# A change to a kernel

A Trainium2 kernel in raw Bass. Each change is traced through the code before it is run; then its result is given, and at the end why.

## The inputs

From the reference program:

~~~python
D_MODEL = 1024
BATCH = 1
SEQ = 256
DEPTH = 2
N_A_LAYERS = DEPTH // 2
N_B_LAYERS = DEPTH - N_A_LAYERS
EPS = 1e-6
D_FF = 2816
FFN_RES = 0.5
HGRN_HEADS = 8
HGRN_EXPAND = 128
HGRN_F_DIM = HGRN_HEADS * HGRN_EXPAND
HGRN_V_HEAD = D_MODEL // HGRN_HEADS
HGRN_CHUNK = 64
HGRN_IN_DIM = 2 * HGRN_F_DIM + 2 * D_MODEL
DIFF_HEADS = 8
DIFF_HEAD_DIM = D_MODEL // (2 * DIFF_HEADS)
DIFF_V_DIM = 2 * DIFF_HEAD_DIM
DIFF_Q_DIM = 2 * DIFF_HEADS * DIFF_HEAD_DIM
DIFF_KV_DIM = 2 * DIFF_HEADS * DIFF_HEAD_DIM + DIFF_HEADS * DIFF_V_DIM
Q_BLOCK = 128
N_BUCKETS = 32
MAX_DISTANCE = 128
kernel_name = "yoco_hgrn2_diffattn_macaron"
_drawn_inputs = setup_inputs
def setup_inputs(seed: int = 0) -> dict:
    key = jax.random.key(seed)
    ks = jax.random.split(key, 16)
    f32 = jnp.float32
    def nrm(k, shape, fan_in):
        return jax.random.normal(k, shape, f32) * fan_in ** -0.5
    def gain(k, shape):
        return 1.0 + 0.02 * jax.random.normal(k, shape, f32)
    return {
        "x": jax.random.normal(ks[0], (BATCH, SEQ, D_MODEL), f32),
        "norm_w": gain(ks[1], (DEPTH, 3, D_MODEL)),
        "ffn_w_in": nrm(ks[2], (DEPTH, 2, D_MODEL, 2 * D_FF), D_MODEL),
        "ffn_w_out": nrm(ks[3], (DEPTH, 2, D_FF, D_MODEL), D_FF),
        "hgrn_w_in": nrm(ks[4], (N_A_LAYERS, D_MODEL, HGRN_IN_DIM), D_MODEL),
        "hgrn_lower_bounds": 0.1 * jax.random.normal(ks[5], (DEPTH, HGRN_F_DIM), f32),
        "hgrn_gnorm_w": gain(ks[6], (N_A_LAYERS, HGRN_V_HEAD)),
        "hgrn_w_out": nrm(ks[7], (N_A_LAYERS, D_MODEL, D_MODEL), D_MODEL),
        "kv_norm_w": gain(ks[8], (D_MODEL,)),
        "w_kv": nrm(ks[9], (D_MODEL, DIFF_KV_DIM), D_MODEL),
        "rel_bias": 0.5 * jax.random.normal(ks[10], (N_BUCKETS, DIFF_HEADS), f32),
        "diff_w_q": nrm(ks[11], (N_B_LAYERS, D_MODEL, DIFF_Q_DIM), D_MODEL),
        "diff_lambda": 0.1 * jax.random.normal(ks[12], (N_B_LAYERS, 4, DIFF_HEAD_DIM), f32),
        "diff_subln_w": gain(ks[13], (N_B_LAYERS, DIFF_V_DIM)),
        "diff_w_out": nrm(ks[14], (N_B_LAYERS, D_MODEL, D_MODEL), D_MODEL),
        "final_norm_w": gain(ks[15], (D_MODEL,)),
    }
def setup_inputs(seed=0):
    import zlib
    import numpy as np
    out = dict(_drawn_inputs(seed))
    spreads = {}
    factors = {'hgrn_lower_bounds': 6.85,
     'hgrn_gnorm_w': 4.164,
     'kv_norm_w': 4.4,
     'diff_subln_w': 5.939,
     'final_norm_w': 2.862}
    for name, (base, spread) in spreads.items():
        noise = np.random.default_rng([zlib.crc32(name.encode()), seed]).standard_normal(out[name].shape)
        drawn = base * np.exp(spread * noise) if base else spread * noise
        out[name] = __import__('jax').numpy.asarray(drawn.astype(out[name].dtype))
    for name, factor in factors.items():
        out[name] = (out[name] * factor).astype(out[name].dtype)
    return out
~~~

## The kernel

This version passes the check below. Parts that the changes do not touch are left out, as marked.

~~~python
import math
import concourse.bass as bass
import numpy as np
from concourse import mybir
from concourse.alu_op_type import AluOpType as ALU
F32 = mybir.dt.float32
F32R = mybir.dt.float32r
U32 = mybir.dt.uint32
ACT = mybir.ActivationFunctionType
AX_X = mybir.AxisListType.X
ds = bass.ds
P = 128
EPS = 1e-6
MASKED = -3.0e38
CHUNK = 64
N_BUCKETS = 32
MAX_DISTANCE = 128
RING = 4
LOTS = 8
def shape_constants(T):
    ident = np.eye(P, dtype=np.float32)
    m, c = np.arange(P)[:, None], np.arange(P)[None, :]
# ... lines 23 to 33 left out
def trunk(nc, x, norm_w, ffn_w_in, ffn_w_out, hgrn_w_in, hgrn_lower_bounds, hgrn_gnorm_w,
          hgrn_w_out, kv_norm_w, w_kv, rel_bias, diff_w_q, diff_lambda, diff_subln_w,
          diff_w_out, final_norm_w, c_ident, c_causal, c_resets, c_onehot, out):
    _, T, D = x.shape
    F = ffn_w_out.shape[2]
    H = rel_bias.shape[1]
    KD, KF, TB = D // P, F // P, T // P
    NP_IN = F // 256
    NP_OUT = D // 256
    HP = H // 2
    DH = diff_lambda.shape[2]
    LAMBDA_INIT = 0.8 - 0.6 * math.exp(-0.3 * 1)
    assert T == 256 and D == 1024 and KF == 22 and H == 8 and DH == 64
    WHOLE = [(0, 4), (4, 4)]
    QUARTERS = [(0, [(0, 3), (3, 3)]), (6, [(0, 3), (3, 2)]),
                (11, [(0, 3), (3, 3)]), (17, [(0, 3), (3, 2)])]
    FFN_SLABS = 2 * NP_IN + 4 * NP_OUT
    S_FFN1 = 0
    S_HGRN = S_FFN1 + FFN_SLABS
    S_HOUT = S_HGRN + 4 * HP
    S_FFN2 = S_HOUT + NP_OUT
    S_KV = S_FFN2 + FFN_SLABS
    S_FFN3 = S_KV + 8
    S_DIFF = S_FFN3 + FFN_SLABS
    S_DOUT = S_DIFF + 4
    S_FFN4 = S_DOUT + NP_OUT
    S_END = S_FFN4 + FFN_SLABS
    FFNS = [(S_FFN1, 0), (S_FFN2, 1), (S_FFN3, 2), (S_FFN4, 3)]
    W_NORM = {0: 0, 1: KD, 2: 2 * KD, 3: 3 * KD, 4: 4 * KD, 5: 5 * KD, 6: 7 * KD}
    W_KV = 6 * KD
    W_LB = 8 * KD
    W_GN = 10 * KD
    W_SUB = W_GN + 1
    NCOL = W_SUB + 1
    VECTORS = [(norm_w.rearrange("l s (c p) -> (l s c) p", p=P), 0),
# ... lines 69 to 73 left out
    def place(name, shape, dt, offset=None):
        size = 4 * int(np.prod(shape[1:]))
        where = at[0] if offset is None else offset
        if offset is None:
            at[0] += -(-size // 32) * 32
        return nc.alloc_sbuf_tensor_at(name, list(shape), dt, offset=where), where
# ... lines 80 to 82 left out
    x_hi, _ = place("x_hi", [P, KD, T], F32R)
    x_lo, _ = place("x_lo", [P, KD, T], F32R)
# ... lines 85 to 91 left out
    rstd_b, _ = place("rstd_b", [P, T], F32)
# ... lines 93 to 107 left out
    neg_mx, p_sum, p_rcp, p_rl = (small[:, a:a + 4] for a in (44, 48, 52, 56))
    sub_w = small[:, 60:61]
    AX_, AY_ = at_hhi + 4 * KD * T, at_hlo + 4 * KD * T
    B2 = 4 * 512
    def scratch(name, shape, offset):
        return place(name, shape, F32, offset)[0]
    x_rows = scratch("x_rows", [P, TB, D], at_z)
    vec_rows = scratch("vec_rows", [P, P], at_z + 8192)
    lam_rows = scratch("lam_rows", [P, 4, DH], at_z + 8704)
    onehot = scratch("onehot", [N_BUCKETS, T], at_z + 9728)
    table = scratch("table", [N_BUCKETS, H], at_z + 10752)
# ... lines 119 to 131 left out
    qi, ki, kd, qe = (scratch(n, [P, 2, T], AY_ + j * B2) for j, n in enumerate(("qi", "ki", "kd", "qe")))
    o_sb = scratch("o_sb", [P, TB, 2, P], AY_ + 4 * B2)
    o_sq = scratch("o_sq", [P, TB, 2, P], AY_ + 5 * B2)
    bias = scratch("bias", [P, H, T], at_z)
    q_T = scratch("q_T", [P, 2 * HP, T], at_z + 8192)
    NS = P + T
    sc = scratch("sc", [P, 2, 2, NS], AX_)
# ... lines 139 to 143 left out
    banks = [nc.alloc_psum_tensor(f"bank{b}", [P, 512], F32) for b in range(8)]
    bias_dram = nc.dram_tensor("bias_scratch", [H, T + P], F32, kind="Internal")
    bias_wide = nc.dram_tensor("bias_wide", [P, H * (T + P)], F32, kind="Internal")
    def sem(name):
        return nc.alloc_semaphore(name)
    lot_landed = [sem(f"lot_landed{j}") for j in range(LOTS)]
    hi_split, lo_split, slab_used = sem("hi_split"), sem("lo_split"), sem("slab_used")
# ... lines 151 to 155 left out
    x_turned, vec_turned, cols_ready = sem("x_turned"), sem("vec_turned"), sem("cols_ready")
    brow_done, brow_ready, bias_stored, bias_widened, bias_landed = (
        sem("brow_done"), sem("brow_ready"), sem("bias_stored"), sem("bias_widened"), sem("bias_landed"))
    lb_step, lb_exp, lam_dot, lam_exp, lam_step = (
        sem("lb_step"), sem("lb_exp"), sem("lam_dot"), sem("lam_exp"), sem("lam_step"))
# ... lines 161 to 164 left out
    sumsq_step, stat_done, ms_ready, rstd_ready, diag_ready, rb_done, rb_ready = (
        sem("sumsq_step"), sem("stat_done"), sem("ms_ready"), sem("rstd_ready"), sem("diag_ready"),
        sem("rb_done"), sem("rb_ready"))
    gate_scaled, silu_ready, hid_ready, hidh_ready, hidl_ready = (
        sem("gate_scaled"), sem("silu_ready"), sem("hid_ready"), sem("hidh_ready"), sem("hidl_ready"))
    fr_ready, fsig_ready, f_ready, lg_ready, bc_ready, d_ready, k_ready = (
        sem("fr_ready"), sem("fsig_ready"), sem("f_ready"), sem("lg_ready"), sem("bc_ready"), sem("d_ready"), sem("k_ready"))
    qr_ready, qsig_ready, q_ready = sem("qr_ready"), sem("qsig_ready"), sem("q_ready")
    e_ready, ki_ready, kqi_ready, qe_ready = sem("e_ready"), sem("ki_ready"), sem("kqi_ready"), sem("qe_ready")
    coreA_done, kdr_ready, aT_ready, coreB_done, st_ready = (
        sem("coreA_done"), sem("kdr_ready"), sem("aT_ready"), sem("coreB_done"), sem("st_ready"))
    hv_ready, gsig_ready, hgate_ready = sem("hv_ready"), sem("gsig_ready"), sem("hgate_ready")
    o_done, o_ready, osq_ready, oss_ready, oms_ready, ors_ready, on_step = (
        sem("o_done"), sem("o_ready"), sem("osq_ready"), sem("oss_ready"), sem("oms_ready"), sem("ors_ready"), sem("on_step"))
    oT_done, oh_ready, ol_ready = sem("oT_done"), sem("oh_ready"), sem("ol_ready")
    kv_ready, qT_ready = sem("kv_ready"), sem("qT_ready")
    sc_done, sc_ready, nmx_ready, exp_ready, rcp_ready, rl_ready, pa_ready, pr_ready, pT_done, pT_ready = (
        sem("sc_done"), sem("sc_ready"), sem("nmx_ready"), sem("exp_ready"), sem("rcp_ready"), sem("rl_ready"),
        sem("pa_ready"), sem("pr_ready"), sem("pT_done"), sem("pT_ready"))
    yw_ready, y_turned, y_ready, y_stored = sem("yw_ready"), sem("y_turned"), sem("y_ready"), sem("y_stored")
    def fh(pair):
        return 2 * (pair % 2), 2 * (pair % 2) + 1
    def u_of(head, c):
        j = (c // 2) * 2 + head
        return banks[6 + c % 2][:, j * P:(j + 1) * P]
    def out_bank(m, c):
        return ((0, 1, 2, 3, 5, 6, 4, 7), (0, 1, 2, 3, 4, 6, 5, 7))[m][c]
    def turn_bank(m):
        return banks[(7, 5)[m]]
    block = nc.Block()
    block.__enter__()
    @block.sync
    def _(sp):
        def lot(s, i, b, src):
            m = 2 * s + b
            kc = src.shape[1]
            if m >= LOTS:
                sp.wait_ge(lo_split, m - LOTS + 1 + 8 * i)
            sp.dma_start(raw[:, m % LOTS, 0:kc, :], src).then_inc(lot_landed[m % LOTS], 16)
        def slab(s, i, w, k_first, lots, col):
            for b, (k0, kc) in enumerate(lots):
                lot(s, i, b, w[:, k_first + k0:k_first + k0 + kc, ds(col, 256)])
        def ffn(base, l, j):
            win = ffn_w_in[l, j].rearrange("(k p) n -> p k n", p=P)
            wout = ffn_w_out[l, j].rearrange("(k p) n -> p k n", p=P)
            def pair(s, i, col):
                slab(s, i, win, 0, WHOLE, col)
                slab(s + 1, i, win, 0, WHOLE, col + F)
            start = 0
            if base == 0:
                pair(0, 0, 0)
                slab(2, 0, win, 0, WHOLE, 256)
                sp.dma_start(table[:], rel_bias).then_inc(tab_landed, 16)
                sp.dma_start(onehot[:], c_onehot).then_inc(tab_landed, 16)
                sp.dma_start(lam_rows[:], diff_lambda[0].partition_broadcast(P)).then_inc(lam_landed, 16)
                sp.dma_start(causal[:], c_causal).then_inc(hg_landed, 16)
                sp.dma_start(resets[:], c_resets).then_inc(hg_landed, 16)
                slab(3, 0, win, 0, WHOLE, 256 + F)
                start = 2
            loops = (NP_IN - start) // 2
            with sp.Fori(0, loops) as i:
                pair(base + 2 * start, i, i * 512 + start * 256)
                pair(base + 2 * start + 2, i, i * 512 + (start + 1) * 256)
            if start + 2 * loops < NP_IN:
                pair(base + 2 * NP_IN - 2, 0, (NP_IN - 1) * 256)
            with sp.Fori(0, NP_OUT) as i:
                for q, (k_first, lots) in enumerate(QUARTERS):
                    slab(base + 2 * NP_IN + q, i, wout, k_first, lots, i * 256)
# ... lines 233 to 243 left out
        who = hgrn_w_out[0].rearrange("(k p) n -> p k n", p=P)
        for dp in range(NP_OUT):
            slab(S_HOUT + dp, 0, who, 0, WHOLE, dp * 256)
        ffn(S_FFN2, 0, 1)
        wkv = w_kv.rearrange("(k p) n -> p k n", p=P)
# ... lines 249 to 253 left out
        for j, col in enumerate((0, 512, 256, 768)):
            slab(S_DIFF + j, 0, wq, 0, WHOLE, col)
        wdo = diff_w_out[0].rearrange("(k p) n -> p k n", p=P)
        for dp in range(NP_OUT):
            slab(S_DOUT + dp, 0, wdo, 0, WHOLE, dp * 256)
        ffn(S_FFN4, 1, 1)
        for j in range(4):
# ... lines 261 to 266 left out
    def _(pe):
        mm = nc.tensor.matmul
        def three(o, whi, wlo, xhi, xlo, first, last):
            mm(o, whi, xhi, start=first, stop=False)
            mm(o, whi, xlo, start=False, stop=False)
            return mm(o, wlo, xhi, start=False, stop=last)
        def split_wait(s, i, b):
            pe.wait_ge(lo_split, 2 * s + b + 1 + 8 * i)
        def features(s, i, lots, outs, ahi, alo, k_first=0, first=True, last=True, act=None, middle=None):
            for g in range(2):
                for b, (k0, kc) in enumerate(lots):
                    if g == 0:
                        split_wait(s, i, b)
                    for k in range(k0, k0 + kc):
                        if act is not None and g == 0:
                            pe.wait_ge(act[0], act[1](k_first + k))
                        final = last and k == lots[-1][0] + lots[-1][1] - 1
                        wc = slice(g * P, (g + 1) * P)
                        ins = three(outs[g], w_hi[:, s % RING, k, wc], w_lo[:, s % RING, k, wc],
                                    ahi[:, k_first + k, :], alo[:, k_first + k, :],
                                    first and k == 0, final)
                if g == 0 and middle is not None:
                    ins.then_inc(middle, 1)
            ins.then_inc(slab_used, 1)
        def tokens(s, i, bank, ahi, alo):
            for tb in range(TB):
                for b, (k0, kc) in enumerate(WHOLE):
                    if tb == 0:
                        split_wait(s, i, b)
                    for k in range(k0, k0 + kc):
                        t = slice(tb * P, (tb + 1) * P)
                        o = bank[:, tb * 256:(tb + 1) * 256]
                        mm(o, ahi[:, k, t], w_hi[:, s % RING, k, :], start=k == 0, stop=False)
                        mm(o, alo[:, k, t], w_hi[:, s % RING, k, :], start=False, stop=False)
                        ins = mm(o, ahi[:, k, t], w_lo[:, s % RING, k, :], start=False, stop=k == KD - 1)
            ins.then_inc(slab_used, 1)
        def two(bank):
            return [bank[:, 0:T], bank[:, T:2 * T]]
        def stat(r):
            pe.wait_ge(sumsq_step, 15 * r)
            for tb in range(TB):
                ins = mm(banks[4][:, tb:tb + 1], sumsq[:, tb * P:(tb + 1) * P], ones[:, 0:1],
                         start=True, stop=True)
            ins.then_inc(stat_done, 1)
        def spread(r):
            pe.wait_ge(diag_ready, r + 1)
            mm(banks[5][:, 0:T], ones[:], diag[:], start=True, stop=True).then_inc(rb_done, 1)
        def x_chunk(r):
            return (xl_ready, lambda k: 8 * r + k + 1)
        def ffn(base, f, r_in, r_out, stats):
            def pair(s, i, p, act=None, mid=()):
                g_bank, u_bank = fh(p)
                if p >= 2 or not isinstance(i, int):
                    pe.wait_ge(gate_scaled, NP_IN * f + p - 1 + 2 * i)
                features(s, i, WHOLE, two(banks[g_bank]), x_hi, x_lo, act=act)
                if mid and r_in:
                    stat(r_in)
                elif mid:
                    pe.wait_ge(tab_landed, 32)
                    mm(banks[3][0:H, 0:T], table[:], onehot[:], start=True, stop=True).then_inc(brow_done, 1)
                if p >= 2 or not isinstance(i, int):
                    pe.wait_ge(hid_ready, NP_IN * f + p - 1 + 2 * i)
                features(s + 1, i, WHOLE, two(banks[u_bank]), x_hi, x_lo)
                if mid:
                    spread(r_in)
            pair(base, 0, 0, act=x_chunk(r_in), mid=stats)
            if r_in == 0:
                pe.wait_ge(brow_ready, 1)
            pair(base + 2, 0, 1)
            with pe.Fori(0, 4) as i:
                pair(base + 4, i, 2)
                pair(base + 6, i, 3)
            pair(base + 20, 0, 10)
            sb = base + 2 * NP_IN
            def out_pair(s, i, c, wait):
                if wait:
                    pe.wait_ge(resid_ready, 8 * r_out + c + 1 - 4 + 1 + 2 * i)
                b = [banks[4 + c % 4][:, 0:T], banks[4 + (c + 1) % 4][:, 0:T]]
                for q, (k_first, lots) in enumerate(QUARTERS):
                    pe.wait_ge(hidl_ready, NP_IN * f + (NP_IN if q == 3 else NP_IN - 1))
                    features(s + q, i, lots, b, h_hi, h_lo, k_first=k_first, first=q == 0,
                             last=q == 3, middle=even_done if q == 3 else None)
            out_pair(sb, 0, 0, False)
            out_pair(sb + 4, 0, 2, False)
            out_pair(sb + 8, 0, 4, True)
            out_pair(sb + 12, 0, 6, True)
        def out_part(base, m, dp, g, k0, k1):
            o = banks[out_bank(m, 2 * dp + g)][:, 0:T]
            for k in range(k0, k1):
                if g == 0 and k % 4 == 0:
                    split_wait(base + dp, 0, k // 4)
                if g == 0:
                    pe.wait_ge(ol_ready, HP * m + k // 2 + 1)
                wc = slice(g * P, (g + 1) * P)
                ring = (base + dp) % RING
                ins = three(o, w_hi[:, ring, k, wc], w_lo[:, ring, k, wc], h_hi[:, k, :], h_lo[:, k, :],
                            k == 0, k == KD - 1)
            if k1 == KD:
                ins.then_inc(slab_used if g else even_done, 1)
        def mixer_out(base, m):
            for dp in range(NP_OUT):
                for g in range(2):
                    out_part(base, m, dp, g, KD - 2 if 2 * dp + g < (7, 6)[m] else 0, KD)
        def turn_out(m, p):
            pe.wait_ge(on_step, (2 * (p + 1) if m == 0 else 2 * HP + p + 1))
            for head in range(2):
                for tb in range(TB):
                    ins = nc.tensor.transpose(turn_bank(m)[:, head * T + tb * P:head * T + (tb + 1) * P],
                                              o_sb[:, tb, head, :], ident[:])
            ins.then_inc(oT_done, 1)
        pe.wait_ge(ident_landed, 16)
        for c in range(KD):
# ... lines 379 to 392 left out
        def core_a(i, after=True):
            pe.wait_ge(kqi_ready, i + 1)
            pe.wait_ge(ki_ready, i + 1)
            if after:
                pe.wait_ge(o_ready, i)
            for tb in range(TB):
                for head in range(2):
# ... lines 400 to 407 left out
        def core_b(i):
            pe.wait_ge(kdr_ready, i + 1)
            pe.wait_ge(hv_ready, i + 1)
            for head in range(2):
                for c in range(3):
                    tok = slice(CHUNK * (c % 2), CHUNK * (c % 2) + CHUNK)
                    ins = mm(u_of(head, c), kd_rows[tok, c // 2, head, :],
                             hv[tok, c // 2, head * P:(head + 1) * P], start=True, stop=True)
            ins.then_inc(coreB_done, 1)
        def core_c(i):
# ... lines 418 to 420 left out
            for tb in range(TB):
                for head in range(2):
# ... lines 423 to 425 left out
                    for c in (2 * tb, 2 * tb + 1):
                        if c:
                            rows = slice(CHUNK * (c % 2), CHUNK * (c % 2) + CHUNK)
                            ins = mm(banks[4][rows, lo:lo + P], qe[:, head, c * CHUNK:(c + 1) * CHUNK],
                                     state[:, head, c - 1, :], start=False, stop=True, skip_group_check=tb == 0)
            ins.then_inc(o_done, 1)
        features(S_HGRN, 0, WHOLE, two(banks[0]), x_hi, x_lo, act=x_chunk(1))
        stat(1)
        features(S_HGRN + 1, 0, WHOLE, two(banks[1]), x_hi, x_lo)
        spread(1)
        tokens(S_HGRN + 2, 0, banks[2], x_hi, x_lo)
        tokens(S_HGRN + 3, 0, banks[3], x_hi, x_lo)
        pe.wait_ge(fr_ready, 1)
        features(S_HGRN + 4, 0, WHOLE, two(banks[0]), x_hi, x_lo)
        core_a(0, after=False)
        def head_pair(s, i, n, last):
            pe.wait_ge(qr_ready, i + n)
            features(s + 1, i, WHOLE, two(banks[1]), x_hi, x_lo)
            core_b(i + n - 1)
            tokens(s + 2, i, banks[2], x_hi, x_lo)
            core_c(i + n - 1)
            pe.wait_ge(hgate_ready, i + n)
            tokens(s + 3, i, banks[3], x_hi, x_lo)
            if not last:
                pe.wait_ge(fr_ready, i + n + 1)
                features(s + 4, i, WHOLE, two(banks[0]), x_hi, x_lo)
                turn_out(0, i + n - 1)
                core_a(i + n)
# ... lines 454 to 457 left out
        pe.wait_ge(qr_ready, HP)
        out_part(S_HOUT, 0, 0, 0, 0, KD - 4)
        turn_out(0, last - 1)
        out_part(S_HOUT, 0, 0, 1, 0, KD - 4)
        core_a(last)
        pe.wait_ge(hv_ready, HP)
        out_part(S_HOUT, 0, 1, 0, 0, KD - 4)
        for g in range(2):
            out_part(S_HOUT, 0, 0, g, KD - 4, KD - 2)
        core_b(last)
        out_part(S_HOUT, 0, 1, 0, KD - 4, KD - 2)
        pe.wait_ge(hgate_ready, HP)
        out_part(S_HOUT, 0, 1, 1, 0, KD - 4)
        core_c(last)
        out_part(S_HOUT, 0, 1, 1, KD - 4, KD - 2)
        for g in range(2):
            out_part(S_HOUT, 0, 2, g, 0, KD - 2)
        pe.wait_ge(o_ready, HP)
        out_part(S_HOUT, 0, 3, 0, 0, KD - 2)
        turn_out(0, last)
        mixer_out(S_HOUT, 0)
        ffn(S_FFN2, 1, 2, 3, True)
        for j in range(8):
            if j >= 4:
                pe.wait_ge(kv_ready, j - 3)
            if j < 4:
                features(S_KV + j, 0, WHOLE, two(banks[j % 4]), kx_hi, kx_lo,
                         act=(kxl_ready, lambda k: k + 1) if j == 0 else None)
            else:
                tokens(S_KV + j, 0, banks[j % 4], kx_hi, kx_lo)
            if j == 0:
                stat(3)
            if j == 1:
                spread(3)
        pe.wait_ge(kv_ready, 8)
        ffn(S_FFN3, 2, 3, 4, False)
        def scores(h):
            pe.wait_ge(qT_ready, 2 if h < 4 else 4)
            if h >= 2:
                pe.wait_ge(sc_ready, 4 * (h - 1))
            rows = slice(DH * (h % 2), DH * (h % 2) + DH)
            for m in range(2):
                bank = banks[2 * (h % 2) + m]
                n = m * HP + h // 2
                mm(bank[:, 0:P], q_T[rows, n, 0:P], k_T[rows, n, 0:P], start=True, stop=True)
                ins = mm(bank[:, P:NS], q_T[rows, n, P:T], k_T[rows, n, 0:T], start=True, stop=True)
            ins.then_inc(sc_done, 1)
        def turn_probs(h):
            pe.wait_ge(pr_ready, 2 * (h + 1))
            for j in range(3):
                ins = nc.tensor.transpose(banks[4][:, j * P:(j + 1) * P], pr[:, h % 2, j * P:(j + 1) * P], ident[:])
            ins.then_inc(pT_done, 1)
        def values(h):
            pe.wait_ge(pT_ready, h + 1)
            if h >= 4 and h % 2 == 0:
                pe.wait_ge(o_ready, HP + h // 2 - 1)
            bank = banks[6 + (h // 2) % 2]
            vc = slice(h * P, (h + 1) * P)
            o0, o1 = (bank[:, (2 * tb + h % 2) * P:(2 * tb + h % 2 + 1) * P] for tb in range(2))
            mm(o0, p_T[:, h % 2, 0:P], v_all[:, 0, vc], start=True, stop=True)
            mm(o1, p_T[:, h % 2, P:2 * P], v_all[:, 0, vc], start=True, stop=False)
            ins = mm(o1, p_T[:, h % 2, 2 * P:NS], v_all[:, 1, vc], start=False, stop=True)
            if h % 2:
                ins.then_inc(o_done, 1)
        for j in range(4):
            features(S_DIFF + j, 0, WHOLE, two(banks[j]), x_hi, x_lo,
                     act=x_chunk(4) if j == 0 else None)
            if j == 0:
                stat(4)
            if j == 1:
                spread(4)
            if j == 2:
                scores(0)
        pe.wait_ge(qT_ready, 4)
        scores(1)
        for h in range(H):
            turn_probs(h)
            if h + 2 < H:
                scores(h + 2)
            values(h)
            if h % 2 and h >= 3:
                turn_out(1, h // 2 - 1)
        turn_out(1, HP - 1)
        for dp in range(NP_OUT - 1):
            for g in range(2):
                out_part(S_DOUT, 1, dp, g, 0, KD - 2)
        mixer_out(S_DOUT, 1)
        ffn(S_FFN4, 3, 5, 6, True)
        for c in range(KD):
            pe.wait_ge(yw_ready, c + 1)
            for tb in range(TB):
                bank = banks[2 * tb + c // 4]
                ins = nc.tensor.transpose(bank[:, (c % 4) * P:(c % 4 + 1) * P], y_w[:, c, tb * P:(tb + 1) * P], ident[:])
        ins.then_inc(y_turned, 1)
        stat(6)
    @block.scalar
    def _(act):
        A = nc.scalar.activation
        def split(s, i, lots):
            for b, (k0, kc) in enumerate(lots):
                split_lot(2 * s + b, i, k0, kc)
        def split_lot(m, i, k0, kc):
            s = m // 2
            act.wait_ge(lot_landed[m % LOTS], 16 * (m // LOTS + 1) + 16 * i)
            if m % 2 == 0 and s >= RING:
                act.wait_ge(slab_used, s - RING + 1 + 4 * i)
            A(w_hi[:, s % RING, k0:k0 + kc, :], raw[:, m % LOTS, 0:kc, :], ACT.Copy).then_inc(hi_split, 1)
        def x_high(r, c, i=0, f=1):
            act.wait_ge(resid_ready, 8 * r + c + 1 + f * i)
            cc = c + f * i
            if r == 3:
                A(kx_hi[:, ds(cc, 1), :], resid[:, ds(cc, 1), :], ACT.Copy,
                  scale=cols[:, ds(cc + W_KV, 1)]).then_inc(kxh_ready, 1)
            A(x_hi[:, ds(cc, 1), :], resid[:, ds(cc, 1), :], ACT.Copy,
              scale=cols[:, ds(cc + W_NORM[r], 1)]).then_inc(xh_ready, 1)
        def ffn(base, f, r_out):
            def pair(s, i, p, lots_g=WHOLE, lots_u=WHOLE):
                split(s + 4, i, lots_g)
                act.wait_ge(gate_scaled, NP_IN * f + p + 1 + 2 * i)
                A(gate_s[:, p % 2, :], gate_s[:, p % 2, :], ACT.Silu).then_inc(silu_ready, 1)
                split(s + 5, i, lots_u)
                act.wait_ge(hid_ready, NP_IN * f + p + 1 + 2 * i)
                A(h_hi[:, ds(2 * p + 4 * i, 2), :], gate_s[:, p % 2, :].rearrange("p (c t) -> p c t", c=2),
                  ACT.Copy).then_inc(hidh_ready, 1)
            pair(base, 0, 0)
            with act.Fori(0, 4) as i:
                pair(base + 2, i, 1)
                pair(base + 4, i, 2)
            pair(base + 18, 0, 9, QUARTERS[0][1], QUARTERS[1][1])
            pair(base + 20, 0, 10, QUARTERS[2][1], QUARTERS[3][1])
            sb = base + 2 * NP_IN
            def out_pair(s, i, dp, lots4):
                for q in range(3):
                    if lots4[q]:
                        split(s + 4 + q, i, lots4[q])
                for g in range(2):
                    if r_out < 6:
                        x_high(r_out, 2 * dp + g, i, 2)
                if lots4[3]:
                    split(s + 7, i, lots4[3])
            with act.Fori(0, NP_OUT - 1) as i:
                out_pair(sb, i, 0, [q[1] for q in QUARTERS])
            nxt = sb + 4 * NP_OUT
            out_pair(nxt - 4, 0, NP_OUT - 1, [WHOLE if nxt + q < S_END else None for q in range(4)])
        def mixer_out(base, r_out):
            for c in range(KD):
                x_high(r_out, c)
                if c == KD - 3:
                    split(base + RING, 0, WHOLE)
            for q in range(1, RING):
                split(base + RING + q, 0, WHOLE)
        def o_square(n):
            act.wait_ge(o_ready, n)
            A(o_sq[:], o_sb[:], ACT.Square).then_inc(osq_ready, 1)
        def o_high(m, n, p, w):
            act.wait_ge(oT_done, n)
            A(h_hi[:, ds(2 * p, 2), :], turn_bank(m)[:].rearrange("p (c t) -> p c t", c=2), ACT.Copy,
              scale=w).then_inc(oh_ready, 1)
        def x_first(c):
            A(x_hi[:, c, :], resid[:, c, :], ACT.Copy,
              scale=cols[:, c + W_NORM[0]:c + W_NORM[0] + 1]).then_inc(xh_ready, 1)
        def resid_chunks(j):
            act.wait_ge(x_turned, j + 1)
            for c in (2 * j, 2 * j + 1):
                A(resid[:, c, :], banks[4 + j][:, (c % 2) * T:(c % 2 + 1) * T], ACT.Copy).then_inc(resid_act, 1)
            for c in (2 * j, 2 * j + 1):
                act.wait_ge(resid_act, c // 4 * 2 + c % 2 + 1)
                x_first(c)
# ... lines 626 to 628 left out
        act.wait_ge(ones_set, 1)
        A(small[:, 61:62], ones[:, 0:1], ACT.Copy)
        act.wait_ge(cols_ready, 1)
        act.wait_ge(resid_ready, 2)
# ... lines 633 to 659 left out
        def head_pair(s, i, prev, first):
            n = i + (0 if first else prev + 1)
            split(s + 4, i, WHOLE)
            act.wait_ge(fr_ready, n + 1)
# ... lines 664 to 676 left out
            if not first:
                o_square(i + prev + 1)
            split(s + 6, i, WHOLE)
            split(s + 7, i, WHOLE)
# ... lines 681 to 684 left out
                ins = A(hgate[:, tb, :], banks[3][:, tb * 256:(tb + 1) * 256], ACT.Sigmoid, scale=r_col[:, tb:tb + 1])
            ins.then_inc(gsig_ready, 1)
            if not first:
                o_high(0, i + prev + 1, i + prev, cols[:, W_GN:W_GN + 1])
        head_pair(S_HGRN, 0, -1, True)
        with act.Fori(0, HP - 1) as i:
            head_pair(S_HGRN + 4, i, 0, False)
        o_square(HP)
        o_high(0, HP, HP - 1, cols[:, W_GN:W_GN + 1])
        mixer_out(S_HOUT, 2)
        ffn(S_FFN2, 1, 3)
        for j in range(8):
            split(S_KV + j + 4, 0, WHOLE)
        ffn(S_FFN3, 2, 4)
        act.wait_ge(bias_widened, 16)
        act.dma_start(bias[:], bass.AP(bias_wide, P - 1, [[H * (T + P) - 1, P], [T + P, H], [1, T]])
                      ).then_inc(bias_landed, 16)
        def exps(h):
            act.wait_ge(nmx_ready, h + 1)
            if h >= 1:
                act.wait_ge(rcp_ready, h)
            for m in range(2):
                for blk, (a, b) in enumerate(((0, P), (P, NS))):
                    j = 2 * m + blk
                    ins = A(sc[:, h % 2, m, a:b], sc[:, h % 2, m, a:b], ACT.Exp, bias=neg_mx[:, j:j + 1],
                            accum_out=p_sum[:, j:j + 1])
            ins.then_inc(exp_ready, 1)
        for j in range(3):
            split(S_DIFF + j + 4, 0, WHOLE)
        exps(0)
        split(S_DIFF + 7, 0, WHOLE)
        for h in range(H):
            if h + 1 < H:
                exps(h + 1)
            act.wait_ge(pT_done, h + 1)
            A(p_T[:, h % 2, :], banks[4][:, 0:NS], ACT.Copy).then_inc(pT_ready, 1)
            if h % 2:
                act.wait_ge(o_done, HP + h // 2 + 1)
                if h >= 3:
                    act.wait_ge(oT_done, HP + h // 2)
                    o_high(1, HP + h // 2, h // 2 - 1, sub_w)
                A(o_sb[:].rearrange("p b h e -> p (b h e)"), banks[6 + (h // 2) % 2][:], ACT.Copy).then_inc(o_ready, 1)
                o_square(HP + h // 2 + 1)
        o_high(1, 2 * HP, HP - 1, sub_w)
        mixer_out(S_DOUT, 5)
        ffn(S_FFN4, 3, 6)
        act.wait_ge(y_turned, 1)
        act.wait_ge(rstd_ready, 7)
        for half in range(2):
            A(y_rows[:, 0, half * 512:(half + 1) * 512], banks[half][:], ACT.Copy, scale=r_col[:, 0:1]).then_inc(y_ready, 1)
    @block.vector
    def _(dve):
        V = nc.vector
        def split(s, i, lots):
            for b, (k0, kc) in enumerate(lots):
                split_lot(2 * s + b, i, k0, kc)
        def split_lot(m, i, k0, kc):
            s = m // 2
            dve.wait_ge(hi_split, m + 1 + 8 * i)
            V.tensor_tensor(w_lo[:, s % RING, k0:k0 + kc, :], raw[:, m % LOTS, 0:kc, :],
                            w_hi[:, s % RING, k0:k0 + kc, :].bitcast(F32), ALU.subtract).then_inc(lo_split, 1)
        def x_low(r, c, i=0, f=1):
            cc = c + f * i
            if r == 3:
                dve.wait_ge(kxh_ready, c + 1 + f * i)
                V.scalar_tensor_tensor(kx_lo[:, ds(cc, 1), :], resid[:, ds(cc, 1), :], cols[:, ds(cc + W_KV, 1)],
                                       kx_hi[:, ds(cc, 1), :].bitcast(F32), ALU.mult, ALU.subtract).then_inc(kxl_ready, 1)
            dve.wait_ge(xh_ready, 8 * r + c + 1 + f * i)
            V.scalar_tensor_tensor(x_lo[:, ds(cc, 1), :], resid[:, ds(cc, 1), :], cols[:, ds(cc + W_NORM[r], 1)],
                                   x_hi[:, ds(cc, 1), :].bitcast(F32), ALU.mult, ALU.subtract).then_inc(xl_ready, 1)
        def bcast(ap):
            return ap[:].unsqueeze(1).to_broadcast([P, 2, T])
        def pair_ap(ap):
            return ap.rearrange("p (c t) -> p c t", c=2)
        def ms(r):
            dve.wait_ge(stat_done, r + 1)
            V.tensor_scalar(m_sq, banks[4][:, 0:2] if r else m_sq, 1.0 / D, EPS, ALU.mult, ALU.add).then_inc(ms_ready, 1)
        def diagonal(r):
            dve.wait_ge(rstd_ready, r + 1)
            for tb in range(TB):
                ins = V.tensor_scalar(diag[:, tb * P:(tb + 1) * P], ident[:], r_col[:, tb:tb + 1], None, ALU.mult)
            ins.then_inc(diag_ready, 1)
        def rb_copy(r):
            dve.wait_ge(rb_done, r + 1)
            V.tensor_copy(rstd_b[:], banks[5][:, 0:T]).then_inc(rb_ready, 1)
        def ffn(base, f, r_in, r_out, stats, n_rb):
            def pair(s, i, p, lots_g=WHOLE, lots_u=WHOLE, first=False):
                if first and stats:
                    if r_in:
                        ms(r_in)
                    split(s + 4, i, lots_g)
                    if r_in:
                        diagonal(r_in)
                    rb_copy(r_in)
                    dve.wait_ge(rb_ready, n_rb)
                dve.wait_ge(slab_used, s + 1 + 4 * i)
                g_bank, u_bank = fh(p)
                V.tensor_tensor(pair_ap(gate_s[:, p % 2, :]), pair_ap(banks[g_bank][:]), bcast(rstd_b),
                                ALU.mult).then_inc(gate_scaled, 1)
                if not (first and stats):
                    split(s + 4, i, lots_g)
                dve.wait_ge(slab_used, s + 2 + 4 * i)
                dve.wait_ge(silu_ready, NP_IN * f + p + 1 + 2 * i)
                V.tensor_tensor(gate_s[:, p % 2, :], gate_s[:, p % 2, :], banks[u_bank][:],
                                ALU.mult).then_inc(hid_ready, 1)
                split(s + 5, i, lots_u)
                dve.wait_ge(hidh_ready, NP_IN * f + p + 1 + 2 * i)
                hh = h_hi[:, ds(2 * p + 4 * i, 2), :]
                V.tensor_tensor(h_lo[:, ds(2 * p + 4 * i, 2), :], pair_ap(gate_s[:, p % 2, :]), hh.bitcast(F32),
                                ALU.subtract).then_inc(hidl_ready, 1)
            pair(base, 0, 0, first=True)
            with dve.Fori(0, 4) as i:
                pair(base + 2, i, 1)
                pair(base + 4, i, 2)
            pair(base + 18, 0, 9, QUARTERS[0][1], QUARTERS[1][1])
            pair(base + 20, 0, 10, QUARTERS[2][1], QUARTERS[3][1])
            sb = base + 2 * NP_IN
            def chunk(s, c, g, done):
                done()
                V.scalar_tensor_tensor(half_out[:, g, :], banks[4 + c % 4][:, 0:T], 0.5, rstd_b[:], ALU.mult,
                                       ALU.mult).then_inc(half_ready, 1)
                dve.wait_ge(half_ready, 8 * f + c + 1)
                V.tensor_tensor(resid[:, c, :], resid[:, c, :], half_out[:, g, :], ALU.add).then_inc(resid_ready, 1)
                if r_out < 6:
                    x_low(r_out, c)
                else:
                    dve.wait_ge(resid_ready, 8 * r_out + c + 1)
                    V.tensor_scalar(y_w[:, c, :], resid[:, c, :], cols[:, W_NORM[6] + c:W_NORM[6] + c + 1], None,
                                    ALU.mult).then_inc(yw_ready, 1)
            for dp in range(NP_OUT):
                s = sb + 4 * dp
                nxt = [(q, s + 4 + q, QUARTERS[q][1] if dp < NP_OUT - 1 else WHOLE) for q in range(4)]
                for q, ns, lots in nxt[:3]:
                    if ns < S_END:
                        split(ns, 0, lots)
                chunk(s, 2 * dp, 0, lambda: dve.wait_ge(even_done, NP_OUT * (r_out - 1) + dp + 1))
                chunk(s, 2 * dp + 1, 1, lambda: dve.wait_ge(slab_used, s + 4))
                if nxt[3][1] < S_END:
                    split(nxt[3][1], 0, nxt[3][2])
        def mixer_out(base, m, r_out):
            for c in range(KD):
                if c % 2 == 0:
                    dve.wait_ge(even_done, NP_OUT * (r_out - 1) + c // 2 + 1)
                else:
                    dve.wait_ge(slab_used, base + c // 2 + 1)
                V.tensor_tensor(resid[:, c, :], resid[:, c, :], banks[out_bank(m, c)][:, 0:T], ALU.add).then_inc(resid_ready, 1)
                if c not in (0, KD - 2):
                    x_low(r_out, c - 1)
                if c == KD - 3:
                    x_low(r_out, c)
                    split(base + RING, 0, WHOLE)
            x_low(r_out, KD - 1)
            for q in range(1, RING):
                split(base + RING + q, 0, WHOLE)
        def o_norm(n, gated):
            dve.wait_ge(osq_ready, n)
            V.tensor_reduce(o_ss.rearrange("p (b h) -> p b h", b=TB), o_sq[:], AX_X, ALU.add).then_inc(oss_ready, 1)
            dve.wait_ge(oss_ready, n)
            V.tensor_scalar(o_ms, o_ss, 1.0 / P, EPS, ALU.mult, ALU.add).then_inc(oms_ready, 1)
        def o_scale(n, gated, n_step):
            dve.wait_ge(ors_ready, n)
            rs = o_rs.unsqueeze(2).to_broadcast([P, 4, P])
            flat = o_sb[:].rearrange("p b h e -> p (b h) e")
            V.tensor_tensor(flat, flat, rs, ALU.mult).then_inc(on_step, 1)
            if gated:
                dve.wait_ge(on_step, n_step - 1)
                V.tensor_tensor(o_sb[:].rearrange("p b h e -> p b (h e)"), o_sb[:].rearrange("p b h e -> p b (h e)"),
                                hgate[:], ALU.mult).then_inc(on_step, 1)
        def o_low(m, n, p, w):
            dve.wait_ge(oh_ready, n)
            V.scalar_tensor_tensor(h_lo[:, ds(2 * p, 2), :], pair_ap(turn_bank(m)[:]), w,
                                   h_hi[:, ds(2 * p, 2), :].bitcast(F32), ALU.mult, ALU.subtract).then_inc(ol_ready, 1)
        def resid_chunks(j):
            dve.wait_ge(x_turned, j + 1)
            for c in (2 * j, 2 * j + 1):
                V.tensor_copy(resid[:, c, :], banks[4 + j][:, (c % 2) * T:(c % 2 + 1) * T]).then_inc(resid_ready, 2)
# ... lines 861 to 902 left out
        V.tensor_scalar(neg_lam, neg_lam, -LAMBDA_INIT, None, ALU.add).then_inc(lam_step, 1)
        V.tensor_scalar(sub_w, cols[:, W_SUB:W_SUB + 1], 1.0 - LAMBDA_INIT, None, ALU.mult).then_inc(lam_step, 1)
        ffn(S_FFN1, 0, 0, 1, True, 1)
        dve.wait_ge(hg_landed, 32)
# ... lines 907 to 909 left out
        def by_chunk(ap):
            return ap[:].rearrange("p h (c j) -> p (h c) j", j=CHUNK)
        def a_evac(n):
            dve.wait_ge(coreA_done, n + 1)
            V.tensor_copy(kd_rows[:].rearrange("p b h e -> p (b h e)"), banks[4][:]).then_inc(kdr_ready, 1)
            V.copy_predicated(a_T[:].rearrange("p h b e -> p (h b) e"),
                              causal[:].bitcast(U32).unsqueeze(1).to_broadcast([P, 4, P]),
                              banks[5][:].rearrange("p (j e) -> p j e", j=4)).then_inc(aT_ready, 1)
        def b_evac(n):
            dve.wait_ge(coreB_done, n + 1)
            for head in range(2):
                V.tensor_copy(state[:, head, 0, :], u_of(head, 0)).then_inc(st_ready, 1)
            for c in (1, 2):
                for head in range(2):
                    dve.wait_ge(st_ready, 6 * n + 2 * c + head - 1)
                    V.scalar_tensor_tensor(state[:, head, c, :], state[:, head, c - 1, :],
                                           e0[:, head, c * CHUNK + CHUNK - 1:c * CHUNK + CHUNK],
                                           u_of(head, c), ALU.mult, ALU.add).then_inc(st_ready, 1)
        def c_evac(n):
            dve.wait_ge(o_done, n + 1)
            V.tensor_copy(o_sb[:].rearrange("p b h e -> p (b h e)"), banks[4][:]).then_inc(o_ready, 1)
        def head_pair(s, i, prev, first):
            n = i + (0 if first else prev + 1)
# ... lines 933 to 939 left out
            dve.wait_ge(slab_used, s + 1 + 4 * i)
            V.tensor_tensor(fr[:], pair_ap(banks[0][:]), bcast(rstd_b), ALU.mult).then_inc(fr_ready, 1)
            if not first:
                split(s + 4, i, WHOLE)
                a_evac(pv)
            dve.wait_ge(slab_used, s + 2 + 4 * i)
            V.tensor_tensor(qr[:], pair_ap(banks[1][:]), bcast(rstd_b), ALU.mult).then_inc(qr_ready, 1)
            split(s + 5, i, WHOLE)
            if not first:
# ... lines 949 to 984 left out
            if not first:
                o_low(0, pv + 1, pv, cols[:, W_GN:W_GN + 1])
        head_pair(S_HGRN, 0, -1, True)
        with dve.Fori(0, HP - 1) as i:
# ... lines 989 to 995 left out
        o_scale(HP, True, 2 * HP)
        o_low(0, HP, last, cols[:, W_GN:W_GN + 1])
        mixer_out(S_HOUT, 0, 2)
        ffn(S_FFN2, 1, 2, 3, True, 3)
# ... lines 1000 to 1002 left out
        rb_copy(3)
        dve.wait_ge(rb_ready, 4)
        for j in range(8):
            dve.wait_ge(slab_used, S_KV + j + 1)
            if j < 4:
                V.tensor_tensor(k_T[:, 2 * j:2 * j + 2, :], pair_ap(banks[j % 4][:]), bcast(rstd_b), ALU.mult).then_inc(kv_ready, 1)
            else:
                for tb in range(TB):
                    ins = V.tensor_scalar(v_all[:, tb, (j - 4) * 256:(j - 3) * 256], banks[j % 4][:, tb * 256:(tb + 1) * 256],
                                          r_col[:, tb:tb + 1], None, ALU.mult)
                ins.then_inc(kv_ready, 1)
            if j > 0:
                split(S_KV + j + 4, 0, WHOLE)
        ffn(S_FFN3, 2, 3, 4, False, 4)
        def add_bias(h):
            dve.wait_ge(sc_done, h + 1)
            for m in range(2):
                for blk, (a, b) in enumerate(((0, P), (P, NS))):
                    j = 2 * m + blk
                    V.tensor_tensor_reduce(out=sc[:, h % 2, m, a:b], in0=banks[2 * (h % 2) + m][:, a:b],
                                           in1=bias[:, h, P - a:T], scale=1.0, scalar=MASKED, op0=ALU.add, op1=ALU.max,
                                           accum_out=neg_mx[:, j:j + 1]).then_inc(sc_ready, 1)
            dve.wait_ge(sc_ready, 4 * (h + 1))
            V.tensor_scalar(neg_mx, neg_mx, -1.0, None, ALU.mult).then_inc(nmx_ready, 1)
        def q_evac(j):
            n = (0, HP, 2, HP + 2)[j]
            dve.wait_ge(slab_used, S_DIFF + j + 1)
            V.scalar_tensor_tensor(q_T[:, n:n + 2, :], pair_ap(banks[j][:]), DH ** -0.5, bcast(rstd_b),
                                   ALU.mult, ALU.mult).then_inc(qT_ready, 1)
        ms(4)
        split(S_DIFF + 4, 0, WHOLE)
        diagonal(4)
        rb_copy(4)
        dve.wait_ge(rb_ready, 5)
        q_evac(0)
        q_evac(1)
        split(S_DIFF + 5, 0, WHOLE)
        q_evac(2)
        dve.wait_ge(bias_landed, 16)
        split(S_DIFF + 6, 0, WHOLE)
        add_bias(0)
        q_evac(3)
        split(S_DIFF + 7, 0, WHOLE)
        dve.wait_ge(lam_step, 3)
        for h in range(H):
            dve.wait_ge(exp_ready, h + 1)
            V.reciprocal(p_rcp, p_sum).then_inc(rcp_ready, 1)
            if h + 1 < H:
                add_bias(h + 1)
            dve.wait_ge(rcp_ready, h + 1)
            V.tensor_scalar(p_rl[:, 0:2], p_rcp[:, 2:4], neg_lam, None, ALU.mult).then_inc(rl_ready, 1)
            for blk, (a, b) in enumerate(((0, P), (P, NS))):
                V.tensor_scalar(pa[:, a:b], sc[:, h % 2, 0, a:b], p_rcp[:, blk:blk + 1], None, ALU.mult).then_inc(pa_ready, 1)
            dve.wait_ge(rl_ready, h + 1)
            dve.wait_ge(pa_ready, 2 * (h + 1))
            for blk, (a, b) in enumerate(((0, P), (P, NS))):
                V.scalar_tensor_tensor(pr[:, h % 2, a:b], sc[:, h % 2, 1, a:b], p_rl[:, blk:blk + 1], pa[:, a:b],
                                       ALU.mult, ALU.add).then_inc(pr_ready, 1)
            if h % 2 and h >= 3:
                o_low(1, HP + h // 2, h // 2 - 1, sub_w)
            if h % 2 == 0 and h >= 2:
                o_norm(HP + h // 2, False)
                o_scale(HP + h // 2, False, 0)
        o_norm(2 * HP, False)
        o_scale(2 * HP, False, 0)
        o_low(1, 2 * HP, HP - 1, sub_w)
        mixer_out(S_DOUT, 1, 5)
        ffn(S_FFN4, 3, 5, 6, True, 6)
        ms(6)
        dve.wait_ge(y_turned, 1)
        dve.wait_ge(rstd_ready, 7)
        dve.wait_ge(y_ready, 2)
        for half in range(2):
            V.tensor_scalar(y_rows[:, 1, half * 512:(half + 1) * 512], banks[2 + half][:], r_col[:, 1:2], None,
                            ALU.mult).then_inc(y_ready, 1)
    @block.gpsimd
    def _(pool):
        G = nc.gpsimd
        G.memset(ones[:], 1.0).then_inc(ones_set, 1)
        G.memset(neg_half, -0.5).then_inc(neg_set, 1)
        G.memset(bias_rows[:, T:T + P], MASKED).then_inc(brow_set, 1)
        G.memset(a_T[:], 0.0).then_inc(aT_zeroed, 1)
        pool.wait_ge(neg_set, 1)
        def stats(r):
            pool.wait_ge(resid_ready, 8 * r + 1)
            G.tensor_tensor(sumsq[:], resid[:, 0, :], resid[:, 0, :], ALU.mult).then_inc(sumsq_step, 1)
            with pool.Fori(1, KD) as c:
                pool.wait_ge(resid_ready, c + 8 * r + 1)
                pool.wait_ge(sumsq_step, c * 2 + 15 * r - 16)
                G.tensor_tensor(square[:], resid[:, ds(c, 1), :], resid[:, ds(c, 1), :], ALU.mult).then_inc(sumsq_step, 1)
                pool.wait_ge(sumsq_step, c * 2 + 15 * r - 15)
                G.tensor_tensor(sumsq[:], sumsq[:], square[:], ALU.add).then_inc(sumsq_step, 1)
            pool.wait_ge(ms_ready, r + 1)
            G.tensor_tensor(r_col, m_sq, neg_half[:, 0:2], ALU.pow).then_inc(rstd_ready, 1)
        def o_rstd(n):
            pool.wait_ge(oms_ready, n)
            G.tensor_tensor(o_rs, o_ms, neg_half, ALU.pow).then_inc(ors_ready, 1)
# ... lines 1100 to 1130 left out
_INS = ["x", "norm_w", "ffn_w_in", "ffn_w_out", "hgrn_w_in", "hgrn_lower_bounds", "hgrn_gnorm_w", "hgrn_w_out",
        "kv_norm_w", "w_kv", "rel_bias", "diff_w_q", "diff_lambda", "diff_subln_w", "diff_w_out", "final_norm_w"]
def kernel(**inputs):
# ... lines 1134 to 1139 left out
    for name, a in given.items():
        arrays[f"in_{name}"] = a
        args.append(nc.dram_tensor(f"in_{name}", a.shape, mybir.dt.from_np(a.dtype), kind="ExternalInput").ap())
    shape = given["x"].shape
    args.append(nc.dram_tensor("out_y", shape, F32, kind="ExternalOutput").ap())
    trunk(nc, *args)
    r = _run(nc, [arrays], core_ids=[0])
    return r.results[0]["out_y"]
~~~

## The check

Each version is built for the chip and then run in the instruction-level simulator with its race detector on. The run must end, and the outputs must be finite and agree with the reference within bounds. A version can fail by a data race, a semaphore race, a deadlock, NaN or inf, wrong values, a read of memory that it has not written, or a refusal by the build. The simulator fills memory that was never written with NaN and refuses most reads of bytes that still belong to an earlier tile. The race detector takes semaphore waits and drains, with what follows from them, as order. Queue order serves between TensorE's matmuls and transposes, except in the row-tile case below; on another engine it does not order a compute instruction's write after an earlier compute instruction's read, whatever the distance. It also counts as data races, when nothing orders them, two engines on one PSUM bank and 32-partition quadrant, reads included; two matmuls from different row tiles of one tiling mode into one bank and quadrant; and two Pool instructions in which different Q7 cores both read or both write the same 16 partitions, the cores being counted from each operand's start partition. A wait on an engine's compute instruction covers its earlier compute instructions. Most reads of SBUF or PSUM bytes last written under another tensor's name are refused, padding included.

## Change 1, to the kernel above

~~~diff
--- before.py
+++ after.py
@@ -189,6 +189,8 @@
         return banks[6 + c % 2][:, j * P:(j + 1) * P]
     def out_bank(m, c):
         return ((0, 1, 2, 3, 5, 6, 4, 7), (0, 1, 2, 3, 4, 6, 5, 7))[m][c]
+    def q_bank(j):
+        return (0, 1, 6, 7)[j]
     def turn_bank(m):
         return banks[(7, 5)[m]]
     block = nc.Block()
@@ -520,7 +522,7 @@
             if h % 2:
                 ins.then_inc(o_done, 1)
         for j in range(4):
-            features(S_DIFF + j, 0, WHOLE, two(banks[j]), x_hi, x_lo,
+            features(S_DIFF + j, 0, WHOLE, two(banks[q_bank(j)]), x_hi, x_lo,
                      act=x_chunk(4) if j == 0 else None)
             if j == 0:
                 stat(4)
@@ -528,8 +530,7 @@
                 spread(4)
             if j == 2:
                 scores(0)
-        pe.wait_ge(qT_ready, 4)
-        scores(1)
+                scores(1)
         for h in range(H):
             turn_probs(h)
             if h + 2 < H:
@@ -537,10 +538,13 @@
             values(h)
             if h % 2 and h >= 3:
                 turn_out(1, h // 2 - 1)
+        pe.wait_ge(sc_ready, 4 * H)
+        parts = [(dp, g) for dp in range(NP_OUT - 1) for g in range(2)]
+        for dp, g in parts:
+            out_part(S_DOUT, 1, dp, g, 0, KD - 4)
+        for dp, g in parts:
+            out_part(S_DOUT, 1, dp, g, KD - 4, KD - 2)
         turn_out(1, HP - 1)
-        for dp in range(NP_OUT - 1):
-            for g in range(2):
-                out_part(S_DOUT, 1, dp, g, 0, KD - 2)
         mixer_out(S_DOUT, 1)
         ffn(S_FFN4, 3, 5, 6, True)
         for c in range(KD):
@@ -709,22 +713,27 @@
                     ins = A(sc[:, h % 2, m, a:b], sc[:, h % 2, m, a:b], ACT.Exp, bias=neg_mx[:, j:j + 1],
                             accum_out=p_sum[:, j:j + 1])
             ins.then_inc(exp_ready, 1)
-        for j in range(3):
-            split(S_DIFF + j + 4, 0, WHOLE)
+        def o_rows(p):
+            act.wait_ge(o_done, HP + p + 1)
+            if p:
+                act.wait_ge(oT_done, HP + p)
+                o_high(1, HP + p, p - 1, sub_w)
+            A(o_sb[:].rearrange("p b h e -> p (b h e)"), banks[6 + p % 2][:], ACT.Copy).then_inc(o_ready, 1)
+            o_square(HP + p + 1)
+        split(S_DIFF + 4, 0, WHOLE)
+        split(S_DIFF + 5, 0, WHOLE)
         exps(0)
-        split(S_DIFF + 7, 0, WHOLE)
+        split(S_DIFF + 6, 0, WHOLE)
         for h in range(H):
+            if h % 2 == 0 and h >= 2:
+                o_rows(h // 2 - 1)
             if h + 1 < H:
                 exps(h + 1)
+            if h == 0:
+                split(S_DIFF + 7, 0, WHOLE)
             act.wait_ge(pT_done, h + 1)
             A(p_T[:, h % 2, :], banks[4][:, 0:NS], ACT.Copy).then_inc(pT_ready, 1)
-            if h % 2:
-                act.wait_ge(o_done, HP + h // 2 + 1)
-                if h >= 3:
-                    act.wait_ge(oT_done, HP + h // 2)
-                    o_high(1, HP + h // 2, h // 2 - 1, sub_w)
-                A(o_sb[:].rearrange("p b h e -> p (b h e)"), banks[6 + (h // 2) % 2][:], ACT.Copy).then_inc(o_ready, 1)
-                o_square(HP + h // 2 + 1)
+        o_rows(HP - 1)
         o_high(1, 2 * HP, HP - 1, sub_w)
         mixer_out(S_DOUT, 5)
         ffn(S_FFN4, 3, 6)
@@ -1027,7 +1036,7 @@
         def q_evac(j):
             n = (0, HP, 2, HP + 2)[j]
             dve.wait_ge(slab_used, S_DIFF + j + 1)
-            V.scalar_tensor_tensor(q_T[:, n:n + 2, :], pair_ap(banks[j][:]), DH ** -0.5, bcast(rstd_b),
+            V.scalar_tensor_tensor(q_T[:, n:n + 2, :], pair_ap(banks[q_bank(j)][:]), DH ** -0.5, bcast(rstd_b),
                                    ALU.mult, ALU.mult).then_inc(qT_ready, 1)
         ms(4)
         split(S_DIFF + 4, 0, WHOLE)
@@ -1037,18 +1046,13 @@
         q_evac(0)
         q_evac(1)
         split(S_DIFF + 5, 0, WHOLE)
-        q_evac(2)
         dve.wait_ge(bias_landed, 16)
+        add_bias(0)
         split(S_DIFF + 6, 0, WHOLE)
-        add_bias(0)
-        q_evac(3)
-        split(S_DIFF + 7, 0, WHOLE)
         dve.wait_ge(lam_step, 3)
         for h in range(H):
             dve.wait_ge(exp_ready, h + 1)
             V.reciprocal(p_rcp, p_sum).then_inc(rcp_ready, 1)
-            if h + 1 < H:
-                add_bias(h + 1)
             dve.wait_ge(rcp_ready, h + 1)
             V.tensor_scalar(p_rl[:, 0:2], p_rcp[:, 2:4], neg_lam, None, ALU.mult).then_inc(rl_ready, 1)
             for blk, (a, b) in enumerate(((0, P), (P, NS))):
@@ -1058,11 +1062,18 @@
             for blk, (a, b) in enumerate(((0, P), (P, NS))):
                 V.scalar_tensor_tensor(pr[:, h % 2, a:b], sc[:, h % 2, 1, a:b], p_rl[:, blk:blk + 1], pa[:, a:b],
                                        ALU.mult, ALU.add).then_inc(pr_ready, 1)
+            if h + 1 < H:
+                add_bias(h + 1)
+            if h == 0:
+                q_evac(2)
+                q_evac(3)
+                split(S_DIFF + 7, 0, WHOLE)
+            if h % 2 == 0 and h >= 4:
+                o_low(1, HP + h // 2 - 1, h // 2 - 2, sub_w)
             if h % 2 and h >= 3:
-                o_low(1, HP + h // 2, h // 2 - 1, sub_w)
-            if h % 2 == 0 and h >= 2:
                 o_norm(HP + h // 2, False)
                 o_scale(HP + h // 2, False, 0)
+        o_low(1, 2 * HP - 1, HP - 2, sub_w)
         o_norm(2 * HP, False)
         o_scale(2 * HP, False, 0)
         o_low(1, 2 * HP, HP - 1, sub_w)
~~~

### Trace

1. The diff in order.
   - `q_bank(j)` maps 0..3 to banks 0, 1, 6, 7.
   - PE `features(S_DIFF + j)` writes those banks. `scores(1)` moves up to j == 2, and `pe.wait_ge(qT_ready, 4)` goes.
   - PE tail: `sc_ready` 4*H wait, six half-filled `out_part` groups split at KD-4, `turn_out(1, HP - 1)` later.
   - ACT: `o_rows(p)` (banks 6/7, `o_sb`, `o_high`, `o_square`) runs at h = 2p+2. Splits of S_DIFF+4..7 are reordered around `exps`.
   - DVE: `q_evac` reads `q_bank`. `q_evac(2)`, `q_evac(3)` and the split of S_DIFF+7 move into h == 0. `add_bias(h + 1)` goes after `pr`. `o_low` and `o_norm` shift.

2. Do features into banks 6 and 7 overwrite unread FFN3 output? FFN3 chunks 6 and 7 sit in banks 6 and 7, read by `chunk`. Features j=0 waits through `x_chunk(4)` for `xl_ready` 8*4+8 = 40 at k=7. That is `x_low(4, 7)`, behind both bank reads on DVE. Closed.

3. Do `scores(0)` and `scores(1)` have operands and free banks? Both wait `qT_ready` 2.
   - For h=1, n = 0 and HP; `q_evac(0)` fills 0:2 and `q_evac(1)` fills HP:HP+2. Scores 2 and 3 use n = 1 and HP+1, also covered. Scores 4 waits for 4.
   - Banks 0 and 1 are released by those two evacuations.
   - Banks 2 and 3 now hold no query result; their last readers precede FFN3's hidden values, awaited in its `out_pair`.
   - Closed.

4. Does the start deadlock?
   - PE: features 0, 1, 2, scores 0, 1, features 3. DVE `add_bias(0)` needs `sc_done` 1. ACT `exps(0)` follows splits +4 and +5, needing `slab_used` up to S_DIFF+2.
   - ACT split +6 needs S_DIFF+3, reached by features 2. DVE split +6 waits for that `hi_split`, after `exps(0)`, whose `nmx_ready` 1 is already given.
   - At h=0 DVE `add_bias(1)` needs `sc_done` 2, given without `q_evac(2)`. ACT `exps(1)` then gets `nmx_ready` 2. Split +7 needs `slab_used` S_DIFF+4 from features 3. DVE `q_evac(3)` needs the same.
   - No cycle.

5. Who reads and rewrites bank 6? `q_evac(2)` reads `banks[q_bank(2)]`, bank 6, all 128 partitions. It now follows `pr` of h=0 and `add_bias(1)` on DVE. `values(0)` writes `banks[6 + (0 // 2) % 2]`, bank 6, columns 0:128 and 256:384. Does anything order the write after the read?
   - PE reaches it through `turn_probs(0)`, waiting `pr_ready` 2, which precedes `q_evac(2)`.
   - `scores(2)` waits `qT_ready` 2 (`q_evac(1)`) and `sc_ready` 4 (`add_bias(0)`).
   - `values(0)` waits `pT_ready` 1; its `o_ready` wait applies only for h >= 4.

6. Can `pT_ready` 1 bring the order through ACT? Before the `p_T` copy ACT runs `exps(1)` (`nmx_ready` 2, `rcp_ready` 1), split +7 and the `pT_done` 1 wait. `nmx_ready` 2 is the last instruction of `add_bias(1)`, immediately before `q_evac(2)`, and covers only earlier DVE work.
   - Split +7 waits for `lot_landed` and `slab_used` S_DIFF+4. SP issues its lots m = 2*S_DIFF+14 and +15 after `lo_split` 2*S_DIFF+7 and +8: slab S_DIFF+3, split in FFN3's last output pair. DVE's own split +7 is not awaited by ACT.
   - `slab_used` S_DIFF+4 comes from PE.
   - Hence no wait carries `q_evac(2)` to `values(0)`. The DVE read and PE write of bank 6, same quadrants, are unordered. The Trainium skill, on PSUM, says two engines in one bank and quadrant at once collide and must be guarded by semaphore.

7. Is bank 7 exposed too? `values(2)` first writes it, after `scores(4)` waited `qT_ready` 4 in iteration h=2. Closed. `values(1)` follows `pr_ready` 4, issued after `q_evac(2)`. Only `values(0)` is open.

8. Does moving `add_bias` expose `pa`, `p_rl` or `p_rcp` to write-after-read on DVE? `exps(h)` waits `nmx_ready` h+1, now issued after `pr` of h-1, and DVE waits `exp_ready` h+1 before rewriting them. Ordered. For `sc`, `add_bias(h + 1)` waits `sc_done` h+2; that `scores(h + 1)` follows `turn_probs(h - 1)`, which waited on `pr` of h-1. Ordered. For `pr[:, h % 2]`, `sc_done` h+1 follows `turn_probs(h - 2)`.

9. Middle and last trips of the output pipeline.
   - ACT h=2 `o_rows(0)` awaits `o_done` HP+1 from `values(1)`. DVE h=3 normalises; PE `turn_out(1, 0)` runs at h=3. ACT h=4 `o_rows(1)` awaits `oT_done` HP+1; DVE h=4 `o_low` follows.
   - Last: `o_rows(3)` awaits `oT_done` HP+3 from `turn_out(1, 2)` at PE h=7, fed by DVE h=7. `o_low(1, 2 * HP - 1, ...)` follows.
   - `values(4)` awaits `o_ready` HP+1 before bank 6, `values(6)` HP+2 before bank 7.
   - Bank 5: `turn_out(1, 1)` awaits `on_step` 2*HP+2 at DVE h=5, behind `o_low` at h=4.
   - No deadlock.

10. Do the early `out_part` groups hit a live bank? They use banks 0, 1, 2, 3, 4, 6. `sc_ready` 32 releases 0..3; `pT_ready` 8 releases 4. Bank 6 is read by `o_rows(2)` at ACT h=6, before the h=7 copy giving `pT_ready` 8. The waits `ol_ready` HP+2 and HP+3 are met before `turn_out(1, HP - 1)`. Closed.

11. Weighing: shapes, operands, values and waits elsewhere hold. The one fault is the bank 6 pair of step 5, unordered by any wait even if timing happens to separate the accesses. The detector, which takes only waits and drains as order between two engines, should report a data race.

Verdict before the run: it fails with a data race (chance of passing: 4 in 100).

### Result

The version failed with a data race.

~~~text
PsumBankConflict: PSUM bank conflict (core 0): PE WRITE(bank6) and the earlier DVE READ(bank6) both use PSUM bank 6, partitions 0-31, and nothing orders them: the earlier instruction is DVE instruction #687 and engine PE is only synchronized with DVE instructions through #686.
Prior Instruction I-9969 : DVE TensorScalarPtr wait:S[slab_used]>=145 out=[dt.float32@q_T_106_set+512:[[2048, 128], [1, 512]]] in=[dt.float32@bank6_set:[[512, 128], [1, 512]], 0.125, dt.float32@rstd_b_61_set:[[256, 128], [0, 2], [1, 256]]] op0=AluOpType.mult reverse0=False op1=AluOpType.mult reverse1=False apply_transpose=False is_tensor_scalar_addr=False is_scalar_tensor_tensor=True is_tensor_tensor_scan=False negate_second_output=False  update:S[qT_ready]++1
Current Instruction I-6013 :  PE Matmult wait:S[pT_ready]>=1 out=[dt.float32@bank6_set:[[512, 128], [1, 128]]] in=[dt.float32@v_all_58_set:[[2048, 128], [1, 128]], dt.float32@p_T_110_set:[[768, 128], [1, 128]]] start_tensor_calc=True stop_tensor_calc=True tile_size=(128, 128) tile_position=(0, 0) 
~~~

## Trying a fix

Steps 5 and 6 found this fault. DVE instruction #687 is `q_evac(2)`, waiting `slab_used` 145; PE, the matmul of `values(0)` behind `pT_ready` 1, knows DVE only through #686, the end of `add_bias(1)`. The repair gives PE `qT_ready` 3 before that write.

~~~diff
--- before.py
+++ after.py
@@ -512,4 +512,6 @@
         def values(h):
             pe.wait_ge(pT_ready, h + 1)
+            if h == 0:
+                pe.wait_ge(qT_ready, 3)
             if h >= 4 and h % 2 == 0:
                 pe.wait_ge(o_ready, HP + h // 2 - 1)
~~~

`qT_ready` reaches 3 only when `q_evac(2)` has read bank 6, so `values(0)` and the later writers on PE follow it. The new risk is a cycle: `q_evac(2)` needs `sc_done` 2 through `add_bias(1)`, `exp_ready` 1 and the slab of features 2, all given before `values(0)`. Bank 7 is already guarded by `scores(4)` and its `qT_ready` 4. A second fault hidden in the shifted output pipeline or the early `out_part` groups remains possible, but their waits recount cleanly. Chance of passing: 92 in 100.

The patched version passed the check.

The patched version passed, so the run confirms that the one wait lets the program end with no race reported and values within bounds. It was not run on a chip. The patch cures the fault and undoes no line of change 1. It gives up only the freedom of `values(0)` to overlap `q_evac(2)`. No other place needs mending: `values(2)` follows `scores(4)`, which waits for `qT_ready` 4.

## Why change 1 failed

The deciding rule is stated by the check: waits must order two engines on one bank and quadrant. A wait that covers the DVE instruction just before a bank's reader does not cover that reader.

Before change 1 the third query result lay in bank 2, and `pe.wait_ge(qT_ready, 4)` preceded `scores(1)` and all `values`.

The Trainium skill's PSUM page says overlapping accesses collide on hardware and can return wrong data. A chip is therefore exposed, though whether the accesses meet there was not run.

The trace in hindsight. The forecast was right, by the real cause. Step 5 named the bank 6 pair, and step 6 decided it by showing that neither split +7 nor the `p_T` copy carries the order; both hold. The pass of the patched version, which keeps all of change 1, supports steps 3, 4 and 7 to 10 under the simulator's check: no deadlock, and no second race around bank 7, `sc`, `pr` or the early `out_part` groups. No deciding step rested on left-out lines.

To carry over. When a change moves a result to another PSUM bank or moves its evacuation later on a queue, check that the bank's next writer is ordered, by its own wait, by one earlier on its queue or through another engine, after an increment on the evacuation itself or on a later compute instruction or drain of that engine. An increment just before the evacuation is not enough.
